# A change to a kernel

A Trainium2 kernel in Tile. Each change is traced through the code before it is run; then its result is given, and at the end why.

## The inputs

From the reference program:

~~~python
D_MODEL = 1024
BATCH = 1
SEQ = 512
DEPTH = 2
CHUNK = 64
Q_BLOCK = 128
MEM_LEN = 256
N_MIXERS = 2
ROPE_THETA = 500000.0
LN_EPS = 1e-5
DEEPNORM_ALPHA = (2.0 * DEPTH) ** 0.25
DEEPNORM_BETA = (8.0 * DEPTH) ** -0.25
DIFF_HEADS = 8
DIFF_HEAD_DIM = 64
DIFF_ROPE_DIM = DIFF_HEAD_DIM // 4
MLA_HEADS = 8
MLA_Q_RANK = 256
MLA_KV_RANK = 256
MLA_ROPE_DIM = 32
MLA_NOPE_DIM = 96
MLA_V_DIM = 128
IDX_HEADS = 16
IDX_DIM = 64
IDX_ROPE_DIM = IDX_DIM // 4
IDX_TOPK_MAX = 256
MEM_HEADS = 4
MEM_HEAD_DIM = D_MODEL // MEM_HEADS
N_GROUPS = 4
EXPERTS_PER_GROUP = 4
N_EXPERTS = N_GROUPS * EXPERTS_PER_GROUP
EXPERT_TOP_K = 2
EXPERT_FF = 512
N_DIFF_LAYERS = (DEPTH + 1) // 2
N_DSA_LAYERS = DEPTH // 2
kernel_name = "hybrid_diff_dsa_hmoe_deepnorm_encoder"
~~~

The reference program's inputs, by name, type and shape:

~~~text
x: float32 [1, 512, 1024]
mem: float32 [1, 256, 1024]
positions: int32 [1, 512]
a_w_in: float32 [1, 1024, 3072]
a_lambda: float32 [1, 4, 64]
a_subln_g: float32 [1, 128]
a_w_out: float32 [1, 1024, 1024]
b_w_in: float32 [1, 1024, 624]
b_q_norm_g: float32 [1, 256]
b_kv_norm_g: float32 [1, 256]
b_w_uq: float32 [1, 256, 1024]
b_w_qidx: float32 [1, 256, 1024]
b_w_uk: float32 [1, 8, 256, 96]
b_w_uv: float32 [1, 8, 256, 128]
b_w_out: float32 [1, 1024, 1024]
mem_w_kv: float32 [1024, 2048]
xa_w_q: float32 [2, 1024, 1024]
xa_w_out: float32 [2, 1024, 1024]
moe_w_group: float32 [2, 1024, 4]
moe_b_group: float32 [2, 4]
moe_w_expert: float32 [2, 1024, 16]
moe_b_expert: float32 [2, 16]
moe_w_gate: float32 [2, 16, 1024, 512]
moe_w_up: float32 [2, 16, 1024, 512]
moe_w_down: float32 [2, 16, 512, 1024]
ln_g: float32 [2, 3, 1024]
ln_b: float32 [2, 3, 1024]
~~~

## The kernel

This version passes the check below. Parts that the changes do not touch are left out, as marked.

~~~python
import math
import re
from contextlib import ExitStack
import numpy as np
import concourse.bass as bass
import concourse.tile as tile
from concourse import mybir
from concourse._compat import with_exitstack
from concourse.masks import make_identity
F32 = mybir.dt.float32
F32R = mybir.dt.float32r
F16 = mybir.dt.float16
BF16 = mybir.dt.bfloat16
I32 = mybir.dt.int32
AF = mybir.ActivationFunctionType
ALU = mybir.AluOpType
AX = mybir.AxisListType
ENG = mybir.EngineType
P = 128
D = 1024
KD = D // P
S = 512
NT = S // P
MEM = 256
FF = 512
NE = 16
CHUNK = 64
EPS = 1e-5
ALPHA = (2.0 * 2) ** 0.25
NEG = -1.0e30
TOPK = 128
CAP = 128
NONE = 600
BIG = 4096.0
NX = 6
S0 = 2
DBL = (5, 11)
HP = 400
FILL = [["q2"], ["v1", "q3"], ["q4"], ["v2", "q5"], ["m0", "q6"], ["v3", "q7"], ["m1", "m2"], ["m3"]]
NFIRST = 3
NSEC = 4
SCH = 1
PREST = 2
EX = 9
DSA0 = ("P0", "P1", "F0 P2", "F1 P3")
DSA = ("F2 q0 F3 q1 s0 s1 q2 s2 q3 s3 u0 u1 u2 u3 "
       "k0 k1 k2 k3 k4 k5 k6 k7 v0 v1 v2 v3 x1 a0 x2 a1 x3 a2 a3")
LNS = 768
TG = 2
TLNS = 1024
TMAN = {mybir.EngineType.DVE}
SCT = 4
RTB = 12
WB = 6
RB = 3
MDEP = 6
TWO_PI = 2.0 * math.pi
C1 = 6.28125
C2 = float(np.float32(np.round((TWO_PI - C1) * 2.0 ** 19) / 2.0 ** 19))
C3 = float(np.float32(TWO_PI - C1 - C2))
RMAGIC = 1.5 * 2.0 ** 23
PI_IN = 3.1415925
IF_ENG = [ENG.PE, ENG.DVE, ENG.Activation, ENG.Pool, ENG.SP]
@with_exitstack
def encoder(ctx: ExitStack, tc: tile.TileContext, I, out, taps=None):
    nc = tc.nc
    taps = taps or {}
    const = ctx.enter_context(tc.tile_pool(name="const", bufs=1))
    sb = ctx.enter_context(tc.tile_pool(name="sb", bufs=2))
    ps = ctx.enter_context(tc.tile_pool(name="ps", bufs=2, space=bass.MemoryType.PSUM))
    dr = ctx.enter_context(tc.tile_pool(name="dr", bufs=1, space=bass.MemoryType.DRAM))
    def mm(name):
        return ps.tile([P, 512], F32, tag="mm", name=name, bufs=2)
    def tp(name):
        return ps.tile([P, 512], F32, tag="tp", name=name, bufs=2)
    def sc2(name):
        return ps.tile([P, 1024], F32, tag="sc", name=name, bufs=2)
    BUFS = dict(a=3, b=2, c=2, d=2, e=2, f=2, g=2)
    def t4(tag, name, shape=None, dtype=F32):
        return sb.tile(shape or [P, 1024], dtype, tag=tag, name=name, bufs=BUFS[tag])
    def t2(tag, name, shape=None, dtype=F32):
        return sb.tile(shape or [P, 512], dtype, tag=tag, name=name, bufs=BUFS[tag])
    def act8(name, shape, dtype=F32R):
        return sb.tile(shape, dtype, tag="act", name=name, bufs=8)
    def w8(name, shape, dtype=F32R):
        return sb.tile(shape, dtype, tag="W", name=name, bufs=WB)
    def r8(name, shape):
        return sb.tile(shape, F32, tag="R", name=name, bufs=RB)
    class Tall:
        def __init__(self, name, dtype=F32R):
            self.t = [act8(f"{name}{q}", [P, 4, S], dtype) for q in range(2)]
        def __call__(self, k, c=slice(0, S)):
            return self.t[k // 4][:, k % 4, c]
    def small(name, shape, dtype=F32, bufs=2):
        return sb.tile(shape, dtype, tag="_" + re.sub(r"\d+", "", name), name=name, bufs=bufs)
    def tap(name, t_ap):
        if name in taps:
            nc.sync.dma_start(taps[name], t_ap)
    ctx.enter_context(tc.manual_schedule(engines={ENG.SP, ENG.Pool}))
    ident = const.tile([P, P], F32, name="ident")
    make_identity(nc, ident)
    junk = const.tile([P, 1024], BF16, name="junk")
    iota = sb.tile([P, P], F32, tag="e", name="iotaw", bufs=BUFS["e"])
    nc.gpsimd.iota(iota, pattern=[[1, P]], base=0, channel_multiplier=0, allow_small_or_imprecise_dtypes=True)
    iota16 = const.tile([P, P], F16, name="iota16")
    nc.vector.tensor_copy(iota16, iota)
    pidx = const.tile([P, 1], F32, name="pidx")
    nc.gpsimd.iota(pidx, pattern=[[0, 1]], base=0, channel_multiplier=1, allow_small_or_imprecise_dtypes=True)
    tokf = const.tile([P, NT], F32, name="tokf")
    for t in range(NT):
        nc.vector.tensor_scalar(tokf[:, t:t + 1], pidx, float(t * P - NONE), None, op0=ALU.add)
    iotab = const.tile([P, P], F32, name="iotab")
    nc.vector.tensor_scalar(iotab, iota, BIG, None, op0=ALU.add)
    tri = const.tile([P, P], BF16, name="tri")
    nc.vector.tensor_scalar(tri, iota, pidx, None, op0=ALU.is_gt)
    iota_w = iota
    iota = const.tile([P, NE], F32, name="iota")
    nc.vector.tensor_copy(iota, iota_w[:, 0:NE])
    tie = const.tile([P, 4, 4], F32, name="tie")
# ... lines 120 to 122 left out
    ones_b = const.tile([P, P], BF16, name="ones_b")
    nc.vector.memset(ones_b, 1.0)
    mrow = const.tile([1, P], BF16, name="mrow")
    nc.vector.memset(mrow[:, 0:CHUNK], NEG)
    nc.vector.memset(mrow[:, CHUNK:P], 0.0)
    mcol = const.tile([1, P], BF16, name="mcol")
    nc.vector.memset(mcol[:, 0:CHUNK], 0.0)
    nc.vector.memset(mcol[:, CHUNK:P], 1.0)
    posi = const.tile([P, NT], I32, name="posi")
    nc.gpsimd.dma_start(posi, I["positions"].rearrange("o (t p) -> p (o t)", p=P))
    CS = const.tile([P, NT, 32], F32, name="CS")
    SN = const.tile([P, NT, 32], F32, name="SN")
    CSD = const.tile([P, NT, 16], F32, name="CSD")
    SND = const.tile([P, NT, 16], F32, name="SND")
    def rope_tables():
        fr = const.tile([P, 16], F32, name="fr")
# ... lines 139 to 141 left out
        posf = const.tile([P, NT], F32, name="posf")
# ... lines 143 to 162 left out
        nc.vector.tensor_copy(SND, SN.rearrange("p t (n s) -> p t n s", s=2)[:, :, :, 0])
    def rsqrt(x, n, name, mul, add):
        v = small("rsv" + name, [P, n])
        y = small("rsy" + name, [P, n])
# ... lines 167 to 170 left out
        nc.vector.tensor_scalar(yi, v.bitcast(I32), 1, None, op0=ALU.logical_shift_right)
# ... lines 172 to 179 left out
        return y
    def wsplit(raw, hi, lo, scale=None, chunks=1, eng=nc.vector):
        if scale is None:
            n = raw.shape[1] // chunks
            for c in (slice(j * n, j * n + n) for j in range(chunks)):
                nc.scalar.activation(hi[:, c], raw[:, c], AF.Copy)
                eng.tensor_tensor(lo[:, c], raw[:, c], hi[:, c].bitcast(F32), op=ALU.subtract)
        else:
            for k in range(raw.shape[1]):
                nc.scalar.activation(hi[:, k], raw[:, k], AF.Copy, scale=scale(k))
                nc.vector.scalar_tensor_tensor(lo[:, k], raw[:, k], scale(k), hi[:, k].bitcast(F32),
                                               op0=ALU.mult, op1=ALU.subtract)
        return hi, lo
    class Stream:
        def __init__(self):
            self.units, self.raw, self.n = [], {}, 0
        def add(self, name, src, shape=(P, 8, 256), scale=None, alloc=w8, depth=RB):
            loads = src if callable(src) else (lambda raw: [(raw, src)])
            self.units.append((name, loads, list(shape), scale, alloc, depth))
        def ahead(self, depth, q=nc.sync):
            for m in range(self.n, min(self.n + depth, len(self.units))):
                if m not in self.raw:
                    nm, loads, shape, _, alloc, _ = self.units[m]
                    self.raw[m] = r8(f"{nm}r", shape)
                    for sl, src in loads(self.raw[m]):
                        q.dma_start(sl, src)
        def get(self, name, chunks=1, eng=nc.vector):
            n = self.n
            nm, _, shape, scale, alloc, depth = self.units[n]
            assert nm == name, (nm, name)
            self.ahead(1)
            W = wsplit(self.raw[n], alloc(name + "h", shape), alloc(name + "l", shape), scale, chunks, eng)
            self.n += 1
            self.ahead(depth)
            return W
    U = Stream()
    def ts(t):
        return slice(t * P, (t + 1) * P)
    def mm3(o, terms):
        n = len(terms)
        for i, (lh, ll, rh, rl) in enumerate(terms):
            nc.tensor.matmul(o, lh, rh, start=i == 0, stop=False)
            nc.tensor.matmul(o, lh, rl, start=False, stop=False)
            nc.tensor.matmul(o, ll, rh, start=False, stop=i == n - 1)
    def split_evac(hi, lo, src):
        nc.scalar.activation(hi, src, AF.Copy)
        nc.vector.tensor_sub(lo, src, hi.bitcast(F32))
    def to_T(src, hT, t, name, halves=False):
        if halves:
            pts = [mm(f"{name}{q}") for q in range(2)]
# ... lines 230 to 243 left out
    def rope(dst, src, cs, sn, n, half, name):
        c = cs.unsqueeze(1).to_broadcast([P, n, 2 * half])
        t1 = small("rpa", [P, n, 2 * half], bufs=1)
        t2 = small("rpb", [P, n, 2 * half], bufs=1)
        nc.vector.tensor_tensor(t1, src, c, op=ALU.mult)
        nc.vector.tensor_tensor(t2[:, :, 0:half], src[:, :, half:],
                                sn[:, 0:half].unsqueeze(1).to_broadcast([P, n, half]), op=ALU.mult)
        nc.vector.tensor_tensor(t2[:, :, half:], src[:, :, 0:half],
                                sn[:, half:].unsqueeze(1).to_broadcast([P, n, half]), op=ALU.mult)
        nc.vector.tensor_tensor(dst, t1, t2, op=ALU.add)
    gb_cache = {}
    def load_gb(i, j, q=nc.gpsimd):
        g = t4("a", f"g{i}{j}")
        q.dma_start(g, I["ln_g"][i, j].partition_broadcast(P))
        b = t4("a", f"b{i}{j}")
        q.dma_start(b, I["ln_b"][i, j].partition_broadcast(P))
        return g, b
    last_sq = [None]
    def ln_stats(hx, sums, name, eps=EPS):
        nmu = small(name + "m", [P, 1])
        if len(sums) == 2:
            nc.vector.tensor_scalar(nmu, sums[0], sums[1], -1.0 / D, op0=ALU.add, op1=ALU.mult)
        else:
            nc.vector.tensor_scalar(nmu, sums[0], -1.0 / D, None, op0=ALU.mult)
        ss = small(name + "s", [P, 1])
        last_sq[0] = nc.scalar.activation(junk, hx, AF.Square, bias=nmu, accum_out=ss)
        return nmu, rsqrt(ss, 1, name, 1.0 / D, eps)
    def ln_scale(hx, nmu, gb):
        nc.vector.scalar_tensor_tensor(hx, hx, nmu, gb[0], op0=ALU.add, op1=ALU.mult)
    last_shift = [None]
    def ln_shift(hx, rstd, gb, n=LNS):
        c = slice(0, n)
        last = nc.vector.scalar_tensor_tensor(hx[:, c], hx[:, c], rstd, gb[1][:, c], op0=ALU.mult, op1=ALU.add)
        if n < D:
            c = slice(n, D)
            nc.gpsimd.tensor_scalar(hx[:, c], hx[:, c], rstd, None, op0=ALU.mult)
            nc.gpsimd.tensor_tensor(hx[:, c], hx[:, c], gb[1][:, c], op=ALU.add)
        last_shift[0] = last
    def wq4(ap, q):
        return ap[:, q * 256:(q + 1) * 256].rearrange("(k p) n -> p k n", p=P)
    def out_proj(oT, src, ij, name, after, R=None, pre=None):
# ... lines 285 to 287 left out
        for hf in range(2):
            W = [U.get(f"{name}w{hf}{q}") for q in range(2)]
            for t in range(NT):
# ... lines 291 to 300 left out
                if hf == 1:
# ... lines 302 to 307 left out
                    if pre:
                        pre(t)
    def reload(src, name, tags="abcd", q=nc.gpsimd, t0=0):
        hx = []
        for t, tag in enumerate(tags, t0):
            x = t4(tag, f"{name}{t}")
            q.dma_start(x, src[ts(t), :])
            hx.append(x)
        return hx
    def diff_attention(x_ap):
        w_in = I["a_w_in"][0]
        hT = (Tall("xTh"), Tall("xTl"))
# ... lines 320 to 335 left out
        nlam = const.tile([P, 1], F32, name="nlam")
# ... lines 337 to 343 left out
        def qk_proj(h):
            W = U.get(f"wqk{h}") if h else W0
# ... lines 346 to 378 left out
        def v_proj(g):
            W = U.get(f"wv{g}")
            vs[g] = t4("b", f"V{g}", [P, NT, 256])
            for th in range(2):
                pv = mm(f"pv{g}{th}")
                for u in range(2):
                    c = ts(2 * th + u)
                    mm3(pv[:, u * 256:(u + 1) * 256],
                        [(hT[0](k, c), hT[1](k, c), W[0][:, k, :], W[1][:, k, :]) for k in range(8)])
                nc.any.tensor_copy(vs[g][:, 2 * th:2 * th + 2, :], pv.rearrange("p (u n) -> p u n", u=2))
        def attend(h):
            V = vs[h // 2][:, :, ts(h % 2)]
            Q, K = qkT[h][:, 0], qkT[h][:, 1]
# ... lines 392 to 444 left out
    mk_d = dr.tile([4, P, 2, MEM], F32, name="mk_d")
    mv_d = dr.tile([4, P, 2, MEM], F32, name="mv_d")
    memT = []
    def mem_T():
        mh = w8("memTh", [P, 8, MEM])
        ml = w8("memTl", [P, 8, MEM])
        for u in range(2):
            mt = t4("d", f"mem{u}")
            nc.sync.dma_start(mt, I["mem"][0, u * P:(u + 1) * P, :])
            pt = sc2(f"mT{u}")
            for k in range(8):
                nc.tensor.transpose(pt[:, k * P:(k + 1) * P], mt[:, k * P:(k + 1) * P], ident)
            v = pt.rearrange("p (k n) -> p k n", k=8)
            split_evac(mh[:, :, ts(u)], ml[:, :, ts(u)], v)
        memT.extend([mh, ml])
    def mem_kv(h):
# ... lines 461 to 463 left out
        W = U.get(f"mwk{h}")
# ... lines 465 to 472 left out
        W = U.get(f"mwv{h}")
# ... lines 474 to 481 left out
    def mem_attention(i, hT):
        oT = (Tall(f"xoTh{i}"), Tall(f"xoTl{i}"))
        Qs = {}
        def q_proj(h):
            nm = f"{i}{h}"
            W = U.get(f"xwq{nm}")
            Q = Qs[h] = t4("a", f"xQ{nm}", [P, 2, S])
            o = [mm(f"xq{nm}{dt}") for dt in range(2)]
            for hf in range(2):
                c = slice(hf * 256, hf * 256 + 256)
                for dt in range(2):
                    mm3(o[dt][:, c], [(W[0][:, k, ts(dt)], W[1][:, k, ts(dt)], hT[0](k, c), hT[1](k, c))
                                      for k in range(8)])
            for dt in range(2):
                nc.any.tensor_copy(Q[:, dt, :], o[dt])
        def attend(h):
            nm = f"{i}{h}"
            Q = Qs[h]
# ... lines 500 to 538 left out
    h_d = dr.tile([S, D], F32, name="h_d")
    acc_d = dr.tile([S, D], F32, name="acc_d")
# ... lines 541 to 562 left out
        return dict(w=wg, c=rc, lg=small(f"lgs{i}", [P, NT, 20]), lp=None, rank=small(f"rk{i}", [P, NT, 20]),
                    gsel=small(f"rg{i}", [P, NT, 4]), sel=small(f"rs{i}", [P, NT, NE], BF16))
    def router_part(R, t, hf, x, nm):
        pt = tp(f"hTf{nm}")
        for j in range(4):
            nc.tensor.transpose(pt[:, ts(j)], x[:, ts(j)], ident)
        xT = t2("e", f"hTs{nm}")
# ... lines 570 to 593 left out
        nc.vector.scalar_tensor_tensor(R["sel"][:, t].rearrange("p (a b) -> p a b", a=4),
                                       rank[:, 4:20].rearrange("p (a b) -> p a b", a=4), 1.5,
                                       gsel.unsqueeze(2).to_broadcast([P, 4, 4]), op0=ALU.is_lt, op1=ALU.mult)
    def router(i, R):
        lg = R["lg"]
        V = nc.vector
        n_ = [0]
        def T(shape, dtype=F32):
            n_[0] += 1
            if shape[1:] == [NT, NE] and dtype == F32:
                return sb.tile(shape, dtype, tag="rt", name=f"rt{i}_{n_[0]}", bufs=RTB)
            return sb.tile(shape, dtype, tag=f"rt{n_[0]}", name=f"rt{i}_{n_[0]}", bufs=1)
        def bc(x, n):
            return x.unsqueeze(2).to_broadcast([P, NT, n])
# ... lines 608 to 615 left out
        pos0 = T([P, NT, S0])
# ... lines 617 to 627 left out
        val, prm = T([P, NE]), T([P, NE])
# ... lines 629 to 631 left out
        who = []
# ... lines 633 to 661 left out
        for oh in (oh1, oh2):
# ... lines 663 to 669 left out
        gate = T([P, NT])
        V.tensor_reduce(gate, gd, axis=AX.X, op=ALU.add)
# ... lines 672 to 675 left out
        cv = [T([P, NT, 3]), T([P, NT, 3])]
# ... lines 677 to 681 left out
        for k, oh in enumerate((oh1, oh2)):
# ... lines 683 to 695 left out
        xe, xb = T([P, NE]), T([P, NE])
# ... lines 697 to 721 left out
        V.tensor_scalar(xbl, xbl, float(CAP), float(CAP), op0=ALU.mult, op1=ALU.add)
        yield dict(n=nxi, e=xs, ei=xsi, b=xbl)
    def expert_units(i, e):
        def w(nm):
            a = I["moe_w_" + nm][i]
            return a[e] if isinstance(e, int) else a[bass.ds(e, 1)].rearrange("o a b -> (o a) b")
        us = []
        for q in range(2):
            for nm in ("gate", "up"):
                us.append((w(nm)[:, q * 256:(q + 1) * 256].rearrange("(k p) f -> p k f", p=P), [P, 8, 256]))
        for q in range(2):
            us.append((w("down")[q * 256:(q + 1) * 256, :].rearrange("(k p) f -> p k f", p=P), [P, 2, 1024]))
        return us
    last_ix = [None]
    def slot_tokens(pos, nm):
        o = tp(f"pi{nm}")
        for t in range(NT):
            oh = sb.tile([P, P], F32, tag="ohf", name=f"oh{nm}{t}", bufs=2)
            nc.vector.tensor_scalar(oh, iotab, pos[:, t:t + 1], None, op0=ALU.is_equal)
            nc.tensor.matmul(o[:, 0:1], oh, tokf[:, t:t + 1], start=t == 0, stop=t == NT - 1)
        idx = small(f"ix{nm}", [P, 1], I32)
        last_ix[0] = nc.vector.tensor_scalar(idx, o[:, 0:1], float(NONE), None, op0=ALU.add)
        return idx
    def slots(who, cv, e, base, nm, dt=I32):
        pw = small(f"pw{nm}", [P, NT, 3], bufs=2)
        pv = small(f"pv{nm}", [P, NT, 3], bufs=2)
        for k, o in enumerate((pw, pv)):
            nc.vector.scalar_tensor_tensor(o, who[k].unsqueeze(2).to_broadcast([P, NT, 3]), e, cv[k],
                                           op0=ALU.is_equal, op1=ALU.mult)
        nc.vector.tensor_tensor(pw, pw, pv, op=ALU.add)
        o = tp(f"pi{nm}")
        for t in range(NT):
            oh = sb.tile([P, P], F32, tag="ohf", name=f"oh{nm}{t}", bufs=2)
            if base is None:
                nc.vector.tensor_scalar(oh, iotab, pw[:, t, 0:1], None, op0=ALU.is_equal)
            else:
                nc.vector.tensor_scalar(oh, iotab, base, pw[:, t, 0:1], op0=ALU.add, op1=ALU.is_equal)
            nc.tensor.matmul(o[:, 0:2], oh, pw[:, t, 1:3], start=t == 0, stop=t == NT - 1)
        sw = small(f"sw{nm}", [P, 1], bufs=4)
        nc.vector.tensor_copy(sw, o[:, 0:1])
        idx = small(f"sx{nm}", [P, 1], I32, bufs=4)
        nc.vector.tensor_scalar(idx, o[:, 1:2], float(NONE), None, op0=ALU.add)
        return idx, sw, pw
    def gather_begin(nm):
        x = t4("a", f"xg{nm}")
        nc.gpsimd.memset(x, 0.0)
        return x
    def gather(idx, x):
        nc.gpsimd.indirect_dma_start(out=x, out_offset=None, in_=h_d[:, :],
                                     in_offset=bass.IndirectOffsetOnAxis(ap=idx[:, 0:1], axis=0),
                                     bounds_check=S - 1, oob_is_err=False)
    def gathered_T(x, nm, both=None):
        if both is None:
            xh = t4("b", f"xh{nm}", [P, 8, P], F32R)
            xl = t4("c", f"xl{nm}", [P, 8, P], F32R)
        else:
            xh, xl = both
        pt = sc2(f"xgT{nm}")
        for k in range(8):
            nc.tensor.transpose(pt[:, ts(k)], x[:, ts(k)], ident)
        split_evac(xh, xl, pt.rearrange("p (k n) -> p k n", k=8))
        return xh, xl
    def ff_half(q, xT, W, nm):
        xh, xl = xT
        pg = mm(f"pg{nm}{q}")
        pu = mm(f"pu{nm}{q}")
        for j, o in enumerate((pg, pu)):
            U = W(2 * q + j)
            mm3(o[:, 0:256], [(xh[:, k, :], xl[:, k, :], U[0][:, k, :], U[1][:, k, :]) for k in range(8)])
        hid = t2("f", f"hid{nm}{q}", [P, 256])
        with tc.high_priority(offset=HP):
            nc.scalar.activation(hid, pg[:, 0:256], AF.Silu)
            nc.vector.tensor_tensor(hid, hid, pu[:, 0:256], op=ALU.mult)
        return hid
    def hid_T(q, hid, nm):
        pt = tp(f"hT{nm}{q}")
        for f in range(2):
            nc.tensor.transpose(pt[:, ts(f)], hid[:, ts(f)], ident)
        hs = t2("e", f"hs{nm}{q}", [P, 2, 256], F32R)
        with tc.high_priority(offset=HP):
            split_evac(hs[:, 0], hs[:, 1], pt[:, 0:256])
        return hs
    def put_back(y, py, ix, sw):
        nc.scalar.activation(y[:, 0:512], py[:, 0:512], AF.Copy, scale=sw)
        nc.vector.tensor_scalar(y[:, 512:1024], py[:, 512:1024], sw, None, op0=ALU.mult)
        nc.gpsimd.indirect_dma_start(out=acc_d[:, :], out_offset=bass.IndirectOffsetOnAxis(ap=ix[:, 0:1], axis=0),
                                     in_=y, in_offset=None, bounds_check=S - 1, oob_is_err=False,
                                     compute_op=ALU.add)
    def ff_down(hT, W, ix, sw, nm):
        py = sc2(f"py{nm}")
        D_ = [W(4), W(5)]
        for n in range(2):
            c = slice(n * 512, (n + 1) * 512)
            mm3(py[:, c], [(hT[f // 2][:, 0, ts(f % 2)], hT[f // 2][:, 1, ts(f % 2)],
                            D_[f // 2][0][:, f % 2, c], D_[f // 2][1][:, f % 2, c]) for f in range(4)])
        put_back(t4("d", f"y{nm}"), py, ix, sw)
    def down_part(q, py, hs, Dq, halves=(0, 1)):
        for f in range(2):
            for n in halves:
                c = slice(n * 512, (n + 1) * 512)
                for k, (a, b) in enumerate(((0, 0), (0, 1), (1, 0))):
                    nc.tensor.matmul(py[:, c], hs[:, a, ts(f)], Dq[b][:, f, c], start=q == f == k == 0,
                                     stop=q == f == 1 and k == 2)
    PERM, XU = {}, {}
    def moe(i, R, before, after, first):
        rt = router(i, R)
        xg, xT = {}, {}
        blocks = {p: ([p, NE + DBL.index(p)] if p in DBL else [p]) for p in range(NE)}
        for v in range(2):
            xg[v] = gather_begin(f"{i}_{v}")
        pos0 = next(rt)
        SX = {}
        def place(v):
            p = v if v < NE else DBL[v - NE]
            SX[v] = slots(who, cv, prm[:, p:p + 1], None if v < NE else float(CAP), f"{i}_{v}")
        def fetch(p):
            for v in blocks.get(p, []):
                if v not in xg:
                    xg[v] = gather_begin(f"{i}_{v}")
                if v < S0:
                    ix = slot_tokens(pos0[:, :, v], f"{i}_{v}")
                else:
                    place(v)
                    ix = SX[v][0]
                gather(ix, xg[v])
        def turn(p):
            for v in blocks.get(p, []):
                xT[v] = gathered_T(xg.pop(v), f"{i}_{v}")
        def block(j):
            nm = f"{i}_x{j}"
            ix, sw, _ = slots(who, cv, xtra["e"][:, j:j + 1], xtra["b"][:, j:j + 1], nm)
            nc.gpsimd.memset(XG, 0.0)
            gather(ix, XG)
            gathered_T(XG, nm, XT)
            ev = nc.values_load(xtra["ei"][0:1, j:j + 1], engines=[ENG.SP], min_val=0, max_val=NE - 1)
            us = expert_units(i, ev)
            unit = {}
            def W(q):
                if q not in unit:
                    src, shape = us[q]
                    view = [t.rearrange("p (a b) -> p a b", a=shape[1]) for t in [XR[q % 2]] + X[q % 3]]
                    nc.sync.dma_start(view[0], src)
                    wsplit(*view)
                    unit[q] = view[1:]
                return unit[q]
            h0 = ff_half(0, XT, W, nm)
            h1 = ff_half(1, XT, W, nm)
            ff_down([hid_T(0, h0, nm), hid_T(1, h1, nm)], W, ix, sw, nm)
        def extra(j):
            with tc.If(nx > j):
                block(j)
                if j + 1 < NX:
                    extra(j + 1)
        def last_select():
            sel = t2("g", f"bsel{i}", [P, S], F32R)
            ix = small(f"lx{i}", [P, 1])
            nc.vector.tensor_copy(ix, SX[NE - 1][0])
            for t in range(NT):
                nc.vector.tensor_scalar(sel[:, ts(t)], iota16, float(t * P), ix, op0=ALU.add, op1=ALU.is_equal)
            return sel, SX[NE - 1][2]
        fetch(0)
        ix0 = last_ix[0].ins
        with tc.issue_after(ix0):
            for j in range(len(first), NSEC):
                first.append(U.get(f"mw{i}_0_{j}", SCH))
            fetch(1)
        turn(0)
        for p in range(NE):
            bl = blocks[p]
            nm = [f"{i}_{v}" for v in bl]
            unit = {}
            def W(j):
                if j not in unit:
                    if p == 0 and j < len(first):
                        unit[j] = first[j]
                    elif p < S0:
                        with tc.issue_after(ix0):
                            unit[j] = U.get(f"mw{i}_{p}_{j}")
                    else:
                        unit[j] = U.get(f"mw{i}_{p}_{j}")
                return unit[j]
            h = [ff_half(0, xT[v], W, n) for v, n in zip(bl, nm)]
            if p == 0:
                prm, PERM[i] = next(rt)
                who, cv = next(rt)
                for v in range(S0):
                    place(v)
            if p == PREST:
                xtra = next(rt)
            fetch(p + 2)
            if p + 3 == NE:
                sel, wsel = last_select()
            if len(bl) == 1:
                h1 = ff_half(1, xT.pop(p), W, nm[0])
                hT = [hid_T(0, h[0], nm[0])]
                turn(p + 1)
                hT.append(hid_T(1, h1, nm[0]))
                if p + 1 < NE:
                    ff_down(hT, W, *SX[p][:2], nm[0])
            else:
                h1, hT = [], []
                for k, v in enumerate(bl):
                    hT.append(hid_T(0, h[k], nm[k]))
                    h1.append(ff_half(1, xT.pop(v), W, nm[k]))
                    if k == 0:
                        turn(p + 1)
                py = [sc2(f"py{n}") for n in nm]
                for k in range(2):
                    down_part(0, py[k], hT[k], W(4))
                    hT[k] = hid_T(1, h1[k], nm[k])
                for k, v in enumerate(bl):
                    down_part(1, py[k], hT[k], W(5))
                    put_back(t4("d", f"y{nm[k]}"), py[k], *SX[v][:2])
            if p == EX:
                XR = [act8(f"XR{i}{q}", [P, 2048], F32) for q in range(2)]
                X = [[(act8, w8)[k](f"X{i}{q}{k}", [P, 2048]) for k in range(2)] for q in range(3)]
                XG = gather_begin(f"{i}_x")
                XT = (t4("b", f"Xh{i}", [P, 8, P], F32R), t4("c", f"Xl{i}", [P, 8, P], F32R))
                nx = nc.values_load(xtra["n"][0:1, 0:1], engines=IF_ENG, min_val=0, max_val=NX)
                extra(0)
        nm = nm[0]
        W(4), W(5)
        hx = reload(acc_d, f"mhx{i}", "aaab")
        gb = (t4("c", f"mg{i}"), t4("b", f"mb{i}"))
        nc.sync.dma_start(gb[0], I["ln_g"][i, 2].partition_broadcast(P))
        if i == 0:
            U.ahead(RB)
        nc.sync.dma_start(gb[1], I["ln_b"][i, 2].partition_broadcast(P))
        py = sc2(f"py{nm}")
        yh, yl = (t4("d", f"by{v}{i}", [P, D], F32R) for v in "hl")
        down_part(0, py, hT[0], W(4))
        for n in range(2):
            c = slice(n * 512, (n + 1) * 512)
            down_part(1, py, hT[1], W(5), (n,))
            with tc.high_priority(offset=HP):
                split_evac(yh[:, c], yl[:, c], py[:, c])
        before()
        sums, nmu, ss = (small(f"m{v}{i}", [P, NT]) for v in "snq")
        def add(t):
            pc = sc2(f"pc{nm}{t}")
            for n in range(2):
                c = slice(n * 512, (n + 1) * 512)
                nc.tensor.matmul(pc[:, c], sel[:, ts(t)], yh[:, c], start=True, stop=False)
                nc.tensor.matmul(pc[:, c], sel[:, ts(t)], yl[:, c], start=False, stop=True)
            nc.vector.scalar_tensor_tensor(hx[t], pc, wsel[:, t, 1:2], hx[t], op0=ALU.mult, op1=ALU.add,
                                           accum_out=sums[:, t:t + 1])
            nc.vector.tensor_scalar(nmu[:, t:t + 1], sums[:, t:t + 1], -1.0 / D, None, op0=ALU.mult)
            nc.scalar.activation(junk, hx[t], AF.Square, bias=nmu[:, t:t + 1], accum_out=ss[:, t:t + 1])
# ... lines 970 to 983 left out
    def dsa(hT, W3):
# ... lines 985 to 989 left out
        widx = const.tile([P, NT, 16], F32, name="widx")
        pbs = {}
        def compress_mm(t):
            c = ts(t)
            pb = pbs[t] = sc2(f"bp{t}")
            p1, p2 = pb[:, 0:512], pb[:, 512:624]
            for j, W in enumerate(W3[0:2]):
                mm3(p1[:, j * 256:(j + 1) * 256],
                    [(hT[0](k, c), hT[1](k, c), W[0][:, k, :], W[1][:, k, :]) for k in range(8)])
            mm3(p2, [(hT[0](k, c), hT[1](k, c), W3[2][0][:, k, :], W3[2][1][:, k, :]) for k in range(8)])
# ... lines 1000 to 1054 left out
        def qi(t):
            if "qi" not in W2:
                with tc.issue_after(last_shift[0].ins):
                    W2["qi"] = U.get("bwqi")
            qproj(W2["qi"], t, 16, 8, CSD, SND, qiT, "qi")
        def uq(t):
            if "uq" not in W2:
                W2["uq"] = U.get("bwuq")
            qproj(W2["uq"], t, 8, 16, CS, SN, qT, "uq")
# ... lines 1064 to 1092 left out
        def uk(h):
            if "uk" not in W2:
                W2["uk"] = U.get("bwuk")
            Wuk = W2["uk"]
            o = mm(f"bk{h}")
            nc.tensor.matmul(o, emb, krT, start=True, stop=False)
            for k in range(2):
                for a, b in ((0, 0), (0, 1), (1, 0)):
                    nc.tensor.matmul(o, Wuk[a][:, k, h, :], cT[b][:, 2 + k, :], start=False,
                                     stop=k == 1 and a == 1)
            nc.scalar.activation(kT(h), o, AF.Copy)
        V = []
# ... lines 1105 to 1119 left out
        def topk(t):
            m = masks[t]
            for r in range(TOPK // 8):
                m8 = small(f"m8{t}{r}", [P, 8], bufs=4)
                nc.vector.max(m8, m)
                nc.vector.match_replace(out=m, in_to_replace=m8, in_values=m, imm_value=3.0e8 * NEG)
            nc.vector.tensor_scalar(m, m, 3.0e8 * NEG, NEG, op0=ALU.not_equal, op1=ALU.mult)
# ... lines 1127 to 1170 left out
        def run(order):
            for st in order.split():
                steps[st[0]](int(st[1:]))
        return run, oT
    gsub = const.tile([P, 1], F32, name="gsub")
    gq = const.tile([P, 2], F32, name="gq")
    gkv = const.tile([P, 2], F32, name="gkv")
    def plan():
        def k256(ap, c):
            return ap[:, c:c + 256].rearrange("(k p) n -> p k n", p=P)
        def k2(ap):
            return ap.rearrange("(k p) n -> p k n", p=P)
        w_in = I["a_w_in"][0]
        def qk(h):
            def loads(raw):
                return [(raw[:, :, ts(j)],
                         w_in[:, j * D + h * P:j * D + (h + 1) * P].rearrange("(k p) n -> p k n", p=P))
                        for j in range(2)]
            U.add(f"wqk{h}", loads)
        def v(g):
            U.add(f"wv{g}", k256(w_in, 2 * D + g * 256))
        def m(h):
            U.add(f"mwk{h}", k256(I["mem_w_kv"], h * 256))
            U.add(f"mwv{h}", k256(I["mem_w_kv"], D + h * 256))
        for f in ["q0", "v0", "q1"] + sum(FILL, []):
            dict(q=qk, v=v, m=m)[f[0]](int(f[1]))
        def proj(name, ap, scale=None):
            for hf in range(2):
                for q in range(2):
                    U.add(f"{name}w{hf}{q}", k256(ap, hf * 512 + q * 256), scale=scale)
        def bq(k):
            return gq[:, k:k + 1]
        def bkv(k):
            return gkv[:, k:k + 1]
        def heads(ap, w):
            def loads(raw):
                if w < P:
                    nc.gpsimd.memset(raw[:, :, :, 0:P - w], 0.0)
                return [(raw[:, k, :, P - w:], ap[:, ts(k), :].rearrange("h p n -> p h n")) for k in range(2)]
            return loads
# ... lines 1211 to 1229 left out
                def loads(raw, i=i, p=p, j=j):
                    if (i, p) not in XU:
                        e = p
                        if p >= S0:
                            e = nc.values_load(PERM[i][0:1, p:p + 1], engines=[ENG.SP], min_val=0, max_val=NE - 1)
                        XU[i, p] = expert_units(i, e)
                    return [(raw, XU[i, p][j][0])]
# ... lines 1237 to 1243 left out
    h2_d = dr.tile([S, D], F32, name="h2_d")
    oT = diff_attention(x_ap)
    nl = 2
    for i in range(nl):
        hT = (Tall(f"hTh{i}"), Tall(f"hTl{i}"))
        def after0(t, h):
            tap(f"ln{i}0_{t}", h)
            nc.gpsimd.dma_start(h_d[ts(t), :], h)
            to_T(h, hT, t, f"hT{i}{t}")
# ... lines 1253 to 1257 left out
        R = router_begin(i)
        def after1(t, h):
            tap(f"ln{i}1_{t}", h)
            nc.gpsimd.dma_start(h_d[ts(t), :], h)
            nc.sync.dma_start(acc_d[ts(t), :], h)
        first = []
        def pre(t):
            if t < NFIRST:
                first.append(U.get(f"mw{i}_0_{t}"))
        out_proj(oT, h_d, (i, 1), f"xp{i}", after1, R, pre)
        gT, W3, D3 = [], [], []
        def before():
            if i + 1 < nl:
                gT.extend([Tall("gTh"), Tall("gTl")])
                W3.extend(U.get(n, SCT) for n in ("bwq", "bwkv"))
                D3.extend(dsa(gT, W3))
        def after2(t, h):
            tap(f"ln{i}2_{t}", h)
            if i + 1 == nl:
                nc.sync.dma_start(out[0, ts(t), :], h)
            else:
                nc.sync.dma_start(h2_d[ts(t), :], h)
                to_T(h, gT, t, f"gT{i}{t}", True)
                if t == 0:
                    W3.append(U.get("bwr", SCT))
                D3[0](DSA0[t])
# ... lines 1284 to 1287 left out
_INS = ["x", "mem", "positions", "a_w_in", "a_lambda", "a_subln_g", "a_w_out",
# ... lines 1289 to 1292 left out
_OUTS = [((1, 512, 1024), "float32")]
def kernel(**inputs):
# ... lines 1295 to 1298 left out
    for name in _INS:
        a = np.ascontiguousarray(inputs[name])
        arrays[f"in_{name}_dram"] = a
        aps[name] = nc.dram_tensor(f"in_{name}_dram", a.shape, mybir.dt.from_np(a.dtype), kind="ExternalInput").ap()
    outs = [nc.dram_tensor(f"out_{i}_dram", shape, mybir.dt.from_np(np.dtype(d)), kind="ExternalOutput").ap()
# ... lines 1304 to 1309 left out
~~~

## The check

Each version is built for the chip and then run in the instruction-level simulator with its race detector on. The run must end, and the outputs must be finite and agree with the reference within bounds. A version can fail by a data race, a semaphore race, a deadlock, NaN or inf, wrong values, a read of memory that it has not written, or a refusal by the build. The simulator fills memory that was never written with NaN and refuses most reads of bytes that still belong to an earlier tile. Tile gives a tile its slot at its first write; tiles of one tag take their slots in the order in which the code first writes them, while other ready work may be reordered; a deadlock over slots is found when the kernel is built. The race detector takes semaphore waits and drains, with what follows from them, as order. Queue order serves between TensorE's matmuls and transposes, except in the row-tile case below; on another engine it does not order a compute instruction's write after an earlier compute instruction's read, whatever the distance. It also counts as data races, when nothing orders them, two engines on one PSUM bank and 32-partition quadrant, reads included; two matmuls from different row tiles of one tiling mode into one bank and quadrant; and two Pool instructions in which different Q7 cores both read or both write the same 16 partitions, the cores being counted from each operand's start partition. A wait on an engine's compute instruction covers its earlier compute instructions. Most reads of SBUF or PSUM bytes last written under another tensor's name are refused, padding included.

## Change 1, to the kernel above

~~~diff
--- before.py
+++ after.py
@@ -50,7 +50,13 @@
 TLNS = 1024
 TMAN = {mybir.EngineType.DVE}
 SCT = 4
+SCM = 1
+POOLU = ()
+YACT = 0
 RTB = 12
+OHB = 4
+LA = 3
+MAN = {mybir.EngineType.PE, mybir.EngineType.DVE, mybir.EngineType.Activation}
 WB = 6
 RB = 3
 MDEP = 6
@@ -736,32 +742,39 @@
     def slot_tokens(pos, nm):
         o = tp(f"pi{nm}")
         for t in range(NT):
-            oh = sb.tile([P, P], F32, tag="ohf", name=f"oh{nm}{t}", bufs=2)
+            oh = sb.tile([P, P], F32, tag="ohf", name=f"oh{nm}{t}", bufs=OHB)
             nc.vector.tensor_scalar(oh, iotab, pos[:, t:t + 1], None, op0=ALU.is_equal)
             nc.tensor.matmul(o[:, 0:1], oh, tokf[:, t:t + 1], start=t == 0, stop=t == NT - 1)
         idx = small(f"ix{nm}", [P, 1], I32)
         last_ix[0] = nc.vector.tensor_scalar(idx, o[:, 0:1], float(NONE), None, op0=ALU.add)
         return idx
-    def slots(who, cv, e, base, nm, dt=I32):
-        pw = small(f"pw{nm}", [P, NT, 3], bufs=2)
+    def slots_begin(who, cv, e, base, nm):
+        pw = small(f"pw{nm}", [P, NT, 3], bufs=3)
         pv = small(f"pv{nm}", [P, NT, 3], bufs=2)
         for k, o in enumerate((pw, pv)):
             nc.vector.scalar_tensor_tensor(o, who[k].unsqueeze(2).to_broadcast([P, NT, 3]), e, cv[k],
                                            op0=ALU.is_equal, op1=ALU.mult)
         nc.vector.tensor_tensor(pw, pw, pv, op=ALU.add)
-        o = tp(f"pi{nm}")
+        ohs = []
         for t in range(NT):
-            oh = sb.tile([P, P], F32, tag="ohf", name=f"oh{nm}{t}", bufs=2)
+            oh = sb.tile([P, P], F32, tag="ohf", name=f"oh{nm}{t}", bufs=OHB)
             if base is None:
                 nc.vector.tensor_scalar(oh, iotab, pw[:, t, 0:1], None, op0=ALU.is_equal)
             else:
                 nc.vector.tensor_scalar(oh, iotab, base, pw[:, t, 0:1], op0=ALU.add, op1=ALU.is_equal)
-            nc.tensor.matmul(o[:, 0:2], oh, pw[:, t, 1:3], start=t == 0, stop=t == NT - 1)
-        sw = small(f"sw{nm}", [P, 1], bufs=4)
+            ohs.append(oh)
+        return ohs, pw
+    def slots_end(ohs, pw, nm):
+        o = tp(f"pi{nm}")
+        for t in range(NT):
+            nc.tensor.matmul(o[:, 0:2], ohs[t], pw[:, t, 1:3], start=t == 0, stop=t == NT - 1)
+        sw = small(f"sw{nm}", [P, 1], bufs=6)
         nc.vector.tensor_copy(sw, o[:, 0:1])
-        idx = small(f"sx{nm}", [P, 1], I32, bufs=4)
+        idx = small(f"sx{nm}", [P, 1], I32, bufs=6)
         nc.vector.tensor_scalar(idx, o[:, 1:2], float(NONE), None, op0=ALU.add)
         return idx, sw, pw
+    def slots(who, cv, e, base, nm):
+        return slots_end(*slots_begin(who, cv, e, base, nm), nm)
     def gather_begin(nm):
         x = t4("a", f"xg{nm}")
         nc.gpsimd.memset(x, 0.0)
@@ -781,29 +794,34 @@
             nc.tensor.transpose(pt[:, ts(k)], x[:, ts(k)], ident)
         split_evac(xh, xl, pt.rearrange("p (k n) -> p k n", k=8))
         return xh, xl
+    def up(x, Wu, nm):
+        o = mm(nm)
+        mm3(o[:, 0:256], [(x[0][:, k, :], x[1][:, k, :], Wu[0][:, k, :], Wu[1][:, k, :]) for k in range(8)])
+        return o
+    def gate(pg, nm):
+        hid = t2("f", f"hid{nm}", [P, 256])
+        nc.scalar.activation(hid, pg[:, 0:256], AF.Silu)
+        return hid
     def ff_half(q, xT, W, nm):
-        xh, xl = xT
-        pg = mm(f"pg{nm}{q}")
-        pu = mm(f"pu{nm}{q}")
-        for j, o in enumerate((pg, pu)):
-            U = W(2 * q + j)
-            mm3(o[:, 0:256], [(xh[:, k, :], xl[:, k, :], U[0][:, k, :], U[1][:, k, :]) for k in range(8)])
-        hid = t2("f", f"hid{nm}{q}", [P, 256])
-        with tc.high_priority(offset=HP):
-            nc.scalar.activation(hid, pg[:, 0:256], AF.Silu)
-            nc.vector.tensor_tensor(hid, hid, pu[:, 0:256], op=ALU.mult)
+        pg, pu = up(xT, W(2 * q), f"pg{nm}{q}"), up(xT, W(2 * q + 1), f"pu{nm}{q}")
+        hid = gate(pg, f"{nm}{q}")
+        nc.vector.tensor_tensor(hid, hid, pu[:, 0:256], op=ALU.mult)
         return hid
-    def hid_T(q, hid, nm):
-        pt = tp(f"hT{nm}{q}")
+    def hid_T(hid, nm):
+        pt = tp(f"hT{nm}")
         for f in range(2):
             nc.tensor.transpose(pt[:, ts(f)], hid[:, ts(f)], ident)
-        hs = t2("e", f"hs{nm}{q}", [P, 2, 256], F32R)
-        with tc.high_priority(offset=HP):
-            split_evac(hs[:, 0], hs[:, 1], pt[:, 0:256])
+        hs = t2("e", f"hs{nm}", [P, 2, 256], F32R)
+        split_evac(hs[:, 0], hs[:, 1], pt[:, 0:256])
         return hs
-    def put_back(y, py, ix, sw):
-        nc.scalar.activation(y[:, 0:512], py[:, 0:512], AF.Copy, scale=sw)
-        nc.vector.tensor_scalar(y[:, 512:1024], py[:, 512:1024], sw, None, op0=ALU.mult)
+    def scale_rows(y, py, sw):
+        for n in range(2):
+            c = slice(n * 512, (n + 1) * 512)
+            if n == 0 or YACT:
+                nc.scalar.activation(y[:, c], py[:, c], AF.Copy, scale=sw)
+            else:
+                nc.vector.tensor_scalar(y[:, c], py[:, c], sw, None, op0=ALU.mult)
+    def scatter(y, ix):
         nc.gpsimd.indirect_dma_start(out=acc_d[:, :], out_offset=bass.IndirectOffsetOnAxis(ap=ix[:, 0:1], axis=0),
                                      in_=y, in_offset=None, bounds_check=S - 1, oob_is_err=False,
                                      compute_op=ALU.add)
@@ -814,7 +832,9 @@
             c = slice(n * 512, (n + 1) * 512)
             mm3(py[:, c], [(hT[f // 2][:, 0, ts(f % 2)], hT[f // 2][:, 1, ts(f % 2)],
                             D_[f // 2][0][:, f % 2, c], D_[f // 2][1][:, f % 2, c]) for f in range(4)])
-        put_back(t4("d", f"y{nm}"), py, ix, sw)
+        y = t4("d", f"y{nm}")
+        scale_rows(y, py, sw)
+        scatter(y, ix)
     def down_part(q, py, hs, Dq, halves=(0, 1)):
         for f in range(2):
             for n in halves:
@@ -831,22 +851,11 @@
             xg[v] = gather_begin(f"{i}_{v}")
         pos0 = next(rt)
         SX = {}
-        def place(v):
+        def place_begin(v):
             p = v if v < NE else DBL[v - NE]
-            SX[v] = slots(who, cv, prm[:, p:p + 1], None if v < NE else float(CAP), f"{i}_{v}")
-        def fetch(p):
-            for v in blocks.get(p, []):
-                if v not in xg:
-                    xg[v] = gather_begin(f"{i}_{v}")
-                if v < S0:
-                    ix = slot_tokens(pos0[:, :, v], f"{i}_{v}")
-                else:
-                    place(v)
-                    ix = SX[v][0]
-                gather(ix, xg[v])
-        def turn(p):
-            for v in blocks.get(p, []):
-                xT[v] = gathered_T(xg.pop(v), f"{i}_{v}")
+            return slots_begin(who, cv, prm[:, p:p + 1], None if v < NE else float(CAP), f"{i}_{v}")
+        def turn(v):
+            xT[v] = gathered_T(xg.pop(v), f"{i}_{v}")
         def block(j):
             nm = f"{i}_x{j}"
             ix, sw, _ = slots(who, cv, xtra["e"][:, j:j + 1], xtra["b"][:, j:j + 1], nm)
@@ -866,7 +875,7 @@
                 return unit[q]
             h0 = ff_half(0, XT, W, nm)
             h1 = ff_half(1, XT, W, nm)
-            ff_down([hid_T(0, h0, nm), hid_T(1, h1, nm)], W, ix, sw, nm)
+            ff_down([hid_T(h0, f"{nm}0"), hid_T(h1, f"{nm}1")], W, ix, sw, nm)
         def extra(j):
             with tc.If(nx > j):
                 block(j)
@@ -879,68 +888,137 @@
             for t in range(NT):
                 nc.vector.tensor_scalar(sel[:, ts(t)], iota16, float(t * P), ix, op0=ALU.add, op1=ALU.is_equal)
             return sel, SX[NE - 1][2]
-        fetch(0)
-        ix0 = last_ix[0].ins
+        for v in range(S0):
+            gather(slot_tokens(pos0[:, :, v], f"{i}_{v}"), xg[v])
+            if v == 0:
+                ix0 = last_ix[0].ins
+                with tc.issue_after(ix0):
+                    for j in range(len(first), NSEC):
+                        first.append(U.get(f"mw{i}_0_{j}", SCH))
         with tc.issue_after(ix0):
-            for j in range(len(first), NSEC):
-                first.append(U.get(f"mw{i}_0_{j}", SCH))
-            fetch(1)
+            prm, PERM[i] = next(rt)
+            who, cv = next(rt)
+            for v in range(S0):
+                SX[v] = slots_end(*place_begin(v), f"{i}_{v}")
         turn(0)
-        for p in range(NE):
+        unit = dict(enumerate(first))
+        lim = [0]
+        def ahead(n):
+            for m in range(len(unit), min(n, lim[0]) + 1):
+                unit[m] = U.get(f"mw{i}_{m // 6}_{m % 6}", SCM, nc.gpsimd if m % 6 in POOLU and m >= 12 else nc.vector)
+        done = []
+        def position(p, la):
             bl = blocks[p]
             nm = [f"{i}_{v}" for v in bl]
-            unit = {}
+            nxt = blocks.get(p + 1, [])
+            far = blocks.get(p + 2, [])
+            n0 = 6 * p
+            q = [None] * 4
+            def look(k):
+                if k < len(far):
+                    q[k] = place_begin(far[k])
+            def fetch(k):
+                if k < len(far):
+                    v = far[k]
+                    xg[v] = gather_begin(f"{i}_{v}")
+                    SX[v] = slots_end(*q[k], f"{i}_{v}")
+                    gather(SX[v][0], xg[v])
+            def mul(h, pu):
+                nc.vector.tensor_tensor(h, h, pu[:, 0:256], op=ALU.mult)
             def W(j):
-                if j not in unit:
-                    if p == 0 and j < len(first):
-                        unit[j] = first[j]
-                    elif p < S0:
-                        with tc.issue_after(ix0):
-                            unit[j] = U.get(f"mw{i}_{p}_{j}")
-                    else:
-                        unit[j] = U.get(f"mw{i}_{p}_{j}")
-                return unit[j]
-            h = [ff_half(0, xT[v], W, n) for v, n in zip(bl, nm)]
-            if p == 0:
-                prm, PERM[i] = next(rt)
-                who, cv = next(rt)
-                for v in range(S0):
-                    place(v)
-            if p == PREST:
-                xtra = next(rt)
-            fetch(p + 2)
-            if p + 3 == NE:
-                sel, wsel = last_select()
+                return unit[n0 + j]
+            x = xT.pop(bl[0])
+            ahead(n0 + la)
+            pg = up(x, W(0), f"pg{nm[0]}0")
+            ahead(n0 + 1 + la)
+            for f in done:
+                f()
+            done.clear()
+            pu = up(x, W(1), f"pu{nm[0]}0")
+            h = [gate(pg, f"{nm[0]}0")]
             if len(bl) == 1:
-                h1 = ff_half(1, xT.pop(p), W, nm[0])
-                hT = [hid_T(0, h[0], nm[0])]
-                turn(p + 1)
-                hT.append(hid_T(1, h1, nm[0]))
-                if p + 1 < NE:
-                    ff_down(hT, W, *SX[p][:2], nm[0])
+                mul(h[0], pu)
+                look(0)
+                ahead(n0 + 2 + la)
+                pg = up(x, W(2), f"pg{nm[0]}1")
+                fetch(0)
+                hT = [hid_T(h[0], f"{nm[0]}0")]
+                ahead(n0 + 3 + la)
+                pu = up(x, W(3), f"pu{nm[0]}1")
+                h1 = gate(pg, f"{nm[0]}1")
+                mul(h1, pu)
+                look(1)
+                ahead(n0 + 4 + la)
+                if p + 1 == NE:
+                    hT.append(h1)
+                    return hT, nm
+                py = sc2(f"py{nm[0]}")
+                down_part(0, py, hT[0], W(4))
+                fetch(1)
+                hT.append(hid_T(h1, f"{nm[0]}1"))
+                turn(nxt[0])
+                ahead(n0 + 5 + la)
+                down_part(1, py, hT[1], W(5))
+                pys = [py]
             else:
-                h1, hT = [], []
-                for k, v in enumerate(bl):
-                    hT.append(hid_T(0, h[k], nm[k]))
-                    h1.append(ff_half(1, xT.pop(v), W, nm[k]))
-                    if k == 0:
-                        turn(p + 1)
-                py = [sc2(f"py{n}") for n in nm]
+                xb = xT.pop(bl[1])
+                pgb = up(xb, W(0), f"pg{nm[1]}0")
+                mul(h[0], pu)
+                pub = up(xb, W(1), f"pu{nm[1]}0")
+                h.append(gate(pgb, f"{nm[1]}0"))
+                mul(h[1], pub)
+                look(0)
+                ahead(n0 + 2 + la)
+                pg = up(x, W(2), f"pg{nm[0]}1")
+                fetch(0)
+                hT = [hid_T(h[0], f"{nm[0]}0")]
+                ahead(n0 + 3 + la)
+                pu = up(x, W(3), f"pu{nm[0]}1")
+                h1 = [gate(pg, f"{nm[0]}1")]
+                pgb = up(xb, W(2), f"pg{nm[1]}1")
+                mul(h1[0], pu)
+                hT.append(hid_T(h[1], f"{nm[1]}0"))
+                pub = up(xb, W(3), f"pu{nm[1]}1")
+                h1.append(gate(pgb, f"{nm[1]}1"))
+                mul(h1[1], pub)
+                turn(nxt[0])
+                ahead(n0 + 4 + la)
+                pys = [sc2(f"py{n}") for n in nm]
                 for k in range(2):
-                    down_part(0, py[k], hT[k], W(4))
-                    hT[k] = hid_T(1, h1[k], nm[k])
-                for k, v in enumerate(bl):
-                    down_part(1, py[k], hT[k], W(5))
-                    put_back(t4("d", f"y{nm[k]}"), py[k], *SX[v][:2])
-            if p == EX:
-                XR = [act8(f"XR{i}{q}", [P, 2048], F32) for q in range(2)]
-                X = [[(act8, w8)[k](f"X{i}{q}{k}", [P, 2048]) for k in range(2)] for q in range(3)]
-                XG = gather_begin(f"{i}_x")
-                XT = (t4("b", f"Xh{i}", [P, 8, P], F32R), t4("c", f"Xl{i}", [P, 8, P], F32R))
-                nx = nc.values_load(xtra["n"][0:1, 0:1], engines=IF_ENG, min_val=0, max_val=NX)
-                extra(0)
+                    down_part(0, pys[k], hT[k], W(4))
+                    hT[k] = hid_T(h1[k], f"{nm[k]}1")
+                ahead(n0 + 5 + la)
+                for k in range(2):
+                    down_part(1, pys[k], hT[k], W(5))
+            for k, v in enumerate(bl):
+                y = t4("d", f"y{nm[k]}")
+                scale_rows(y, pys[k], SX[v][1])
+                done.append(lambda y=y, v=v: scatter(y, SX[v][0]))
+            if len(nxt) > 1:
+                turn(nxt[1])
+        def part(a, b):
+            with tc.manual_schedule(engines=MAN):
+                lim[0] = 6 * b - 1
+                for p in range(a, b):
+                    r = position(p, LA)
+                for f in done:
+                    f()
+                done.clear()
+            return r
+        part(0, EX + 1)
+        xtra = next(rt)
+        XR = [act8(f"XR{i}{q}", [P, 2048], F32) for q in range(2)]
+        X = [[(act8, w8)[k](f"X{i}{q}{k}", [P, 2048]) for k in range(2)] for q in range(3)]
+        XG = gather_begin(f"{i}_x")
+        XT = (t4("b", f"Xh{i}", [P, 8, P], F32R), t4("c", f"Xl{i}", [P, 8, P], F32R))
+        nx = nc.values_load(xtra["n"][0:1, 0:1], engines=IF_ENG, min_val=0, max_val=NX)
+        extra(0)
+        hT, nm = part(EX + 1, NE)
+        sel, wsel = last_select()
+        def W(j):
+            return unit[6 * NE - 6 + j]
         nm = nm[0]
-        W(4), W(5)
+        ahead(6 * NE)
         hx = reload(acc_d, f"mhx{i}", "aaab")
         gb = (t4("c", f"mg{i}"), t4("b", f"mb{i}"))
         nc.sync.dma_start(gb[0], I["ln_g"][i, 2].partition_broadcast(P))
@@ -950,6 +1028,7 @@
         py = sc2(f"py{nm}")
         yh, yl = (t4("d", f"by{v}{i}", [P, D], F32R) for v in "hl")
         down_part(0, py, hT[0], W(4))
+        hT[1] = hid_T(hT[1], f"{nm}1")
         for n in range(2):
             c = slice(n * 512, (n + 1) * 512)
             down_part(1, py, hT[1], W(5), (n,))
~~~

### Trace

1. Hunks in order.
   - Constants: `OHB = 4`, `LA = 3`, `MAN` (PE, DVE, Activation), `SCM = 1`, `POOLU = ()`, `YACT = 0`.
   - `slots` is split into `slots_begin` (DVE) and `slots_end` (PE, DVE). Tag `ohf` goes from 2 to 4, `pw` from 2 to 3, `sw` and `sx` from 4 to 6.
   - `ff_half` becomes `up` and `gate`; `hid_T` loses an argument and the high priority. Tags `mm`, `tp`, `f`, `e`.
   - `put_back` becomes `scale_rows` and `scatter`; the scatter is deferred through `done`.
   - `fetch`, `place` and `turn` are rewritten. Both first gathers and the router's second and third yields move ahead of `turn(0)`.
   - The expert loop becomes `position(p, la)`, run by `part(0, 10)` and `part(10, 16)` under `manual_schedule(engines=MAN)`. The weight window is `ahead`, capped by `lim`.
   - `xtra = next(rt)` moves from p = 2 to after p = 9. `last_select` and the last `hid_T` move behind the second part.

2. Do the names resolve? `prm`, `who` and `cv` are bound in `moe` before the first `place_begin`. `up` and `gate` are functions of `encoder`; the `gate = T([P, NT])` of `router` is local to it. Both `hid_T` callers in `block` pass the new arguments. `position` has its own `W`, and `moe` later defines `return unit[6 * NE - 6 + j]`, so W(4) is unit 94, as `down_part` needs. Each scatter lambda binds `y=y, v=v`. Closed.

3. Does the unit order match `assert nm == name`? `unit = dict(enumerate(first))` has keys 0 to 3. At p = 0, `ahead(3)` is empty and `ahead(4)` gets `mw{i}_0_4`. Later keys follow `len(unit)`, hence sequentially. In the first part `lim[0]` is 59, so position 9 stops at unit 59; position 10 then gets 60 to 63. In the second part the limit is 95, position 15 gets no further, and `ahead(6 * NE)` adds nothing.

4. Is `PERM[i]` set before `loads` needs it? Raw loads run a few units past a get and first reach unit 12 (`p >= S0`) during the positions. `prm, PERM[i] = next(rt)` now comes before any position. Closed.

5. Manual order on PE, DVE and Activation, with SP and Pool already manual, makes one code order for all five. A cycle then needs a tile whose slot is freed only by a later line. Most of the tags are walked with that test.

6. Tag `mm`, two slots. Single: pg, pu, `gate` reads pg, `mul` reads pu, and the next pg follows. Double (p = 5): pg, pu, gate of pg, then pgb in pg's slot, `mul(h[0], pu)`, then pub in pu's slot. The second half reads `gate(pg)` before `pgb = up(xb, W(2)...)` and `mul(h1[0], pu)` before pub. No slot is wanted early.

7. Tag `f`, two slots. Double: h[0] and h[1] fill both. `hid_T(h[0])` precedes `gate(pg, ...1)`, and `hid_T(h[1])` precedes `gate(pgb, ...1)`. Tag `e`: two hs tiles, and `down_part(0, pys[k], hT[k], W(4))` releases one before the next `hid_T`. Both fit.

8. Tag `sc`, two slots of two banks. Single: py in one, the xgT of `turn(nxt[0])` in the other; `turn(nxt[1])` comes after `scale_rows` has read py. Double: `turn(nxt[0])` evacuates before the second py. Each half of py is a bank of its own, so `start` in one half does not clear the other; the Trainium skill says the first matmul's clear covers its own 2 KiB bank.

9. Tags `b` and `c`, two slots. At p = 4, x4 and x5 are live, and x16 is turned after every `up` of x4. At p = 5, x5 and x16 fill both; `turn(6)` follows `up(x, W(3))`, the last read of x5. After p = 9 only x10 is live, so `XT` takes the other.

10. Tag `a`, three slots. Start: xg0, xg1. p = 0 fetches 2; p = 1 fetches 3 into xg0's slot, already turned. p = 3 fetches 5 and 16 with xg4 waiting: three. p = 4 fetches 6 beside xg5 and xg16, xg4 having been turned at p = 3. After p = 9 xg11 and xg17 wait, and XG is the third. Exactly enough.

11. `ohf`: `slots_begin` holds four one-hots before any matmul, and four slots exist. `look(1)` comes after `fetch(0)`, so the second set never overlaps the first. With the old count of two this would lock; with `OHB` it does not. `pw`: pw15 is the last of its layer under its tag, the extra blocks having tag `_pw_x`, so no tile of that layer waits for the slot that `wsel` holds to `add`.

12. `sx`: at p = 4 the scatter of 3 is issued before `fetch(0)`; live then are 4, 5, 16 and the new 6, four of six. Tag `d`: at p = 5 the y of 4 is handed to its scatter early, then two new y tiles. At p = 9 `part` flushes `done`, so the extra blocks and `reload(acc_d, ...)` come after every earlier scatter in code, and Tile tracks `acc_d`.

13. Weights: is the window too wide? In a single position `ahead(n0 + j + 3)` runs with units n0+j onward live: four. In a double one `ahead(n0 + 1 + la)` gets n0+4 while W(0) is still to be read by `up(xb, W(0), ...)`: five. Again `ahead(n0 + 3 + la)` gets n0+6 with W(2) pending: five, or ten tiles.

14. Slots are 8 under `act` and 6 under `W`, 14 in all. The allocator of the expert units is in a left-out part of `plan`. `act8` alone would give four units and `W` alone three. An alternation gives four and three; five consecutive units put at most three in one kind, which fits. The printed lines do not settle it; `alloc(name + "h")` and `alloc(name + "l")` use one kind per unit. The printed `X` tiles draw on both kinds, which suits the alternation but proves nothing.

15. Extra blocks: `XR` and `X` need five `act` and three `W` slots; `lim` leaves no live unit at that point. `XT`, `XG` and the `d` tile are free by steps 9, 10 and 12.

16. Moved reads: `xtra` is produced before `values_load(xtra["n"])`. The `ix` of v = 0 and v = 1 use two slots of tag `_ix_`. `hT[1]` is a `hid` from position 15, rewritten by `hid_T` before `down_part(1, py, hT[1], ...)`. All were written under their own names.

17. Races and operands: Tile makes the semaphores. `scale_rows` keeps Activation and DVE on separate halves of py, which are separate banks. No Pool operand is in PSUM, since `POOLU` is empty and the scatter reads SBUF.

18. Space: `ohf` grows by 2 x 512 B, the small tags by a few dozen bytes each. The total cannot be formed with router and attention tiles left out. Growth is a little over 1 KiB.

19. Weighing: arithmetic is unchanged term by term, and every printed tag fits in code order. The riskiest new access is the five-unit weight window in positions 5 and 11; the 14 slots close it if units alternate between the two tags. A slot deadlock there would be the first failure if they do not. The forecast is a pass.

Verdict before the run: it passes the check (chance of passing: 75 in 100).

### Result

The version passed the check.

## Why change 1 passed

A near version deadlocked:

~~~text
DeadlockException: Deadlock detected!
Tile XR00_8123 (needed by I-8149, BassTileConditionalBlock from kernel.py::880) is waiting for a slot of tag 'act' of pool 'sb' (bufs=8); only 4 of that tag's slots are held (by mw0_10_0h_7960, mw0_10_0l_7961, mw0_10_2h_8059, mw0_10_2l_8060), but this control-flow block can't start until as many are free as its body uses.
If the tiles on a line above must be live at the same time, raise bufs= for their tag or give some of them another tag.
  line 1382, in kernel: with tile.TileContext(nc, schedule_with_timeline_sim=True) as tc:
~~~

From that version to this one:

~~~diff
--- before.py
+++ after.py
@@ -903,6 +903,7 @@
         turn(0)
         unit = dict(enumerate(first))
+        lim = [0]
         def ahead(n):
-            for m in range(len(unit), min(n, 6 * NE - 1) + 1):
+            for m in range(len(unit), min(n, lim[0]) + 1):
                 unit[m] = U.get(f"mw{i}_{m // 6}_{m % 6}", SCM, nc.gpsimd if m % 6 in POOLU and m >= 12 else nc.vector)
         done = []
@@ -998,6 +999,7 @@
         def part(a, b):
             with tc.manual_schedule(engines=MAN):
+                lim[0] = 6 * b - 1
                 for p in range(a, b):
-                    r = position(p, max(min(LA, 6 * b - 1 - 6 * p), 0) if b == EX + 1 else LA)
+                    r = position(p, LA)
                 for f in done:
                     f()
~~~

The easiest place to break was the border between `part(0, EX + 1)` and `extra(0)`. `XR` and `X` take their slots at their first write, inside `tc.If(nx > j)`. That body uses five `act` slots (two `XR`, three of `X`) and three `W` slots.

The message states the rule that decides: a control-flow block "can't start until as many are free as its body uses".

The line that keeps it right is `lim[0] = 6 * b - 1`, used in `min(n, lim[0])`. With b = 10 no unit past 59 is split before the block, and units 54 to 59 are all read by the end of position 9, so no split weight holds an `act` or `W` slot there.

The near version bounded `ahead` by `6 * NE - 1` = 95. Its look-ahead at p = 9 was `max(min(LA, 6 * b - 1 - 6 * p), 0)` = min(3, 5) = 3, still full. `ahead(n0 + 5 + la)` therefore reached unit 62, three units of expert position 10.

The message lists `mw0_10_0` and `mw0_10_2`, each `h` and `l`: four of eight `act` slots. Four free is one short of five. The readers of those tiles come in code after the block, and their matmuls first write `mm` tiles, which take their slots in code order behind the block's own, so neither could proceed.

On a chip. No chip run of this version is shown, and a pass in the simulator leaves that open.

The trace in hindsight. Step 15 decided it, with step 3: five `act` and three `W` slots, and `lim` leaving no live unit, since position 9 stops at unit 59. The recount agrees. Two side remarks are wrong, and the verdict rests on neither. Step 1 says that both first gathers move ahead of `turn(0)`, but `fetch(0)` and `fetch(1)` already stood before it in the old code; what moves across it is the router's second and third yields and the placing of v = 0 and v = 1. Step 11 says that two `ohf` slots would lock, which the printed lines do not bear out: the first matmul of `slots_end` needs only the first one-hot, and the PE work before it needs nothing that DVE does after `slots_begin`, so the slot comes free and DVE would wait, not lock.

Step 19 ranked the five-unit window of positions 5 and 11 above this border; the near run failed at the border.

Step 14 rested on the unit allocator, which is left out. The result settles that the window fits. The message's `act` list holds units 0 and 2 of position 10 but not unit 1, so alternation between the two tags is likely. Under it, five units starting at an even one take six of eight `act` and four of six `W` slots. The space total left open in step 18 also fits, since the build went through.

To carry over. When a prefetch window runs ahead of a conditional block, count the slots of each tag still held at the block's start by tiles read only after it. Where a tag has room for all of the body's tiles and these take their slots inside it, the free ones must cover them all, so cap the window as an absolute unit index, since a per-position look-ahead also grows with the index inside the position.
